# A change to a kernel

A Trainium2 kernel in Tile. Each change is traced through the code before it is run; then its result is given, and at the end why.

## The inputs

From the reference program:

~~~python
D_MODEL = 2048
BATCH = 1
SEQ = 512
DEPTH = 1
D_MIX = D_MODEL
GLA_HEADS = 4
GLA_DK = 64
GLA_DV = 128
GLA_GATE_RANK = 16
GLA_GATE_NORMALIZER = 16.0
HGRN_HEADS = 4
HGRN_DK = 128
HGRN_DV = 128
MLA_HEADS = 8
MLA_Q_RANK = 512
MLA_KV_RANK = 512
MLA_NOPE = 128
MLA_ROPE = 64
MLA_DV = 128
ROPE_THETA = 10000.0
D_FF = -(-8 * D_MODEL // (3 * 256)) * 256
CHUNK = 64
Q_BLOCK = 128
EPS = 1e-6
IN_SIZES = (
    GLA_HEADS * GLA_DK,
    GLA_HEADS * GLA_DK,
    GLA_HEADS * GLA_DV,
    GLA_GATE_RANK,
    GLA_HEADS * GLA_DV,
    HGRN_HEADS * HGRN_DK,
    HGRN_HEADS * HGRN_DK,
    HGRN_HEADS * HGRN_DV,
    HGRN_HEADS * HGRN_DV,
    MLA_Q_RANK,
    MLA_KV_RANK,
    MLA_ROPE,
)
D_IN = sum(IN_SIZES)
kernel_name = "hybrid_gla_hgrn2_mla_sandwich_trunk"
_first_inputs = setup_inputs
_narrow_inputs = setup_inputs
~~~

The reference program's inputs, by name, type and shape:

~~~text
x: float32 [1, 512, 2048]
positions: int32 [1, 512]
attn_pre_norm: float32 [1, 2048]
w_in: float32 [1, 2048, 4688]
gla_gate_w2: float32 [1, 16, 256]
gla_gate_b: float32 [1, 256]
gla_out_norm: float32 [1, 128]
hgrn_lb_logits: float32 [1, 512]
hgrn_out_norm: float32 [1, 128]
mla_q_norm: float32 [1, 512]
mla_wq_b: float32 [1, 512, 1536]
mla_kv_norm: float32 [1, 512]
mla_wkv_b: float32 [1, 512, 2048]
mla_out_norm: float32 [1, 1024]
w_out: float32 [1, 2048, 2048]
attn_post_norm: float32 [1, 2048]
ffn_pre_norm: float32 [1, 2048]
w_gate: float32 [1, 2048, 5632]
w_up: float32 [1, 2048, 5632]
w_down: float32 [1, 5632, 2048]
ffn_post_norm: float32 [1, 2048]
~~~

## The kernel

This version passes the check below. Parts that the changes do not touch are left out, as marked.

~~~python
from contextlib import ExitStack
import numpy as np
import concourse.bass as bass
import concourse.tile as tile
from concourse import mybir
F32 = mybir.dt.float32
F32R = mybir.dt.float32r
I32 = mybir.dt.int32
U8 = mybir.dt.uint8
AF = mybir.ActivationFunctionType
ALU = mybir.AluOpType
PSUM = bass.MemoryType.PSUM
P = 128
S = 512
D = 2048
KT = D // P
DFF = 5632
FT = DFF // P
EPS = 1e-6
NTT = S // P
NU = 62
NMIX = 15
NEXT = 22
NR = 3
NHU = 30
NEA = 8
NPRE = 24
NUNIT = FT
NLAST = 6
LOGEXP = "natural_log_exp_and_others"
NPOOL = 16
NWARM = 8
LEVELS = (64, 32, 16, 8, 4, 2, 1)
O_GQ, O_GK, O_GV, O_GLOW, O_GOUT = 0, 256, 512, 1024, 1040
O_HQ, O_HF, O_HI, O_HOUT = 1552, 2064, 2576, 3088
O_QC, O_KVC, O_KPE = 3600, 4112, 4624
C_PRE, C_POST, C_FFN = 0, 16, 32
C_MQ, C_MKV, C_MO = 48, 52, 56
C_GO, C_HO, C_LB, C_GB = 64, 65, 66, 70
C_INVF, C_SGN = 72, 73
NCC = 74
TWO_PI = 2.0 * np.pi
M23 = float(1.5 * 2 ** 23)
M34 = float(1.5 * 2 ** 34)
def _bits12(v):
    m, e = np.frexp(v)
    return float(np.ldexp(np.floor(m * 4096.0), e - 12))
# ... lines 48 to 50 left out
class Net:
    def __init__(self, tc, t, out):
        self.tc = tc
        self.nc = tc.nc
        self.t = t
        self.out = out
        self.uid = 0
    def nm(self, s):
        self.uid += 1
        return f"{s}{self.uid}"
    def u(self, dt=F32):
        return self.U.tile([P, 512], dt, tag="u", name=self.nm("u"))
    def mx(self, dt=F32):
        return self.M.tile([P, 512], dt, tag="m", name=self.nm("m"))
    def sm(self, n=4, dt=F32):
        return self.C.tile([P, 8], dt, tag="small", name=self.nm("sm"), bufs=20)[:, :n]
    def acc(self):
        return self.PA.tile([P, 512], F32, tag="acc", name=self.nm("acc"))
    def aux(self):
        return self.PX.tile([P, 512], F32, tag="aux", name=self.nm("aux"))
    def hp(self, off=40000):
        return self.tc.high_priority(off)
    def wload(self, src, n=1024):
        st = self.R.tile([P, 1024], F32, tag="ws", name=self.nm("ws"), bufs=NR)[:, :n]
        self.nc.sync.dma_start(st, src)
        return st
    def whi(self, st, n=1024):
        h = self.R.tile([P, 1024], F32R, tag="wh", name=self.nm("wh"), bufs=NR)[:, :n]
        self.nc.scalar.activation(h, st, AF.Copy)
        return h
    def wlo(self, st, h, n=1024, pool=0):
        nc = self.nc
        lo = self.R.tile([P, 1024], F32R, tag="wl", name=self.nm("wl"), bufs=NR)[:, :n]
        d = n - pool
        nc.vector.tensor_tensor(lo[:, :d], st[:, :d], h[:, :d], op=ALU.subtract)
        if pool:
            nc.gpsimd.tensor_tensor(lo[:, d:], st[:, d:], h[:, d:], op=ALU.subtract)
        return lo
    def wsplit(self, src, n=1024):
        with self.hp():
            st = self.wload(src, n)
            h = self.whi(st, n)
            return h, self.wlo(st, h, n)
    def mm3(self, ps, ah, al, bh, bl, start, stop):
        mm = self.nc.tensor.matmul
        mm(ps, lhsT=ah, rhs=bh, start=start, stop=False)
        mm(ps, lhsT=ah, rhs=bl, start=False, stop=False)
        mm(ps, lhsT=al, rhs=bh, start=False, stop=stop)
    def split(self, src, hi=None, lo=None, alloc=None):
        alloc = alloc or self.u
        hi = alloc(F32R) if hi is None else hi
        lo = alloc(F32R) if lo is None else lo
        self.nc.scalar.activation(hi, src, AF.Copy)
        self.nc.vector.tensor_tensor(lo, src, hi, op=ALU.subtract)
        return hi, lo
    def gemm_fm(self, w, blk, xs, evac, ps=None):
        nk = len(xs)
        ps = ps or [self.acc(), self.acc()]
# ... lines 109 to 116 left out
        with self.hp():
            for c in range(2):
                evac(c, ps[c])
    def gemm_tm(self, w, blk, xs, evac):
        nk = len(xs)
        ps = [self.acc() for _ in range(NTT)]
# ... lines 123 to 132 left out
        with self.hp():
            for tt in range(NTT):
                evac(tt, ps[tt])
    def rstd(self, ss, n, cols, eng=None):
        nc = self.nc
        eng = eng or nc.vector
        v = self.sm(cols)
        nc.vector.tensor_scalar(v, ss, 1.0 / n, EPS, op0=ALU.mult, op1=ALU.add)
        ii = self.sm(cols, I32)
        nc.vector.tensor_scalar(ii, v.bitcast(I32), 1, None, op0=ALU.logical_shift_right)
        y = self.sm(cols)
        nc.vector.tensor_scalar(y.bitcast(I32), ii, -1.0, 1597463007.0,
                                op0=ALU.mult, op1=ALU.add)
        w = self.sm(cols)
        eng.tensor_scalar(v, v, -0.5, None, op0=ALU.mult)
        for _ in range(3):
            eng.tensor_tensor(w, y, y, op=ALU.mult)
            eng.tensor_tensor(w, w, v, op=ALU.mult)
            if eng is nc.vector:
                eng.scalar_tensor_tensor(y, w, 1.5, y, op0=ALU.add, op1=ALU.mult)
            else:
                eng.tensor_scalar(w, w, 1.5, None, op0=ALU.add)
                eng.tensor_tensor(y, y, w, op=ALU.mult)
        return y
    def colsum(self, sqs, ps=None):
        ps = self.aux()[:, :NTT] if ps is None else ps
        for tt in range(NTT):
            for i, sq in enumerate(sqs):
                self.nc.tensor.matmul(ps[:, tt:tt + 1], lhsT=sq[:, tt * P:(tt + 1) * P],
                                      rhs=self.one, start=i == 0, stop=i == len(sqs) - 1)
        return ps
    def bcast(self, r):
        ps = self.aux()
        for tt in range(NTT):
            self.nc.tensor.matmul(ps[:, tt * P:(tt + 1) * P],
                                  lhsT=r[:, tt:tt + 1].broadcast_to([P, P]),
                                  rhs=self.ident, start=True, stop=True)
        return ps
    def colrms(self, sqs, n):
        return self.rstd(self.colsum(sqs), n, NTT)
    def run(self, ctx):
        tc, nc, t = self.tc, self.nc, self.t
        E = ctx.enter_context
        self.C = E(tc.tile_pool(name="cst", bufs=1))
        self.R = E(tc.tile_pool(name="ring", bufs=1))
        self.U = E(tc.tile_pool(name="uni", bufs=NU))
        self.PA = E(tc.tile_pool(name="pacc", bufs=4, space=PSUM))
        self.PX = E(tc.tile_pool(name="paux", bufs=4, space=PSUM))
        nc.scalar.preload_act_table_set(LOGEXP)
        self.consts()
        with tc.tile_pool(name="mix", bufs=NMIX) as self.M:
            c = lambda shape, dt, name: self.M.tile(shape, dt, name=name, bufs=1)
            self.rmask = c([P, 512], F32, "rmask")
            self.causal = c([P, 640], F32, "causal")
            self.w2 = c([P, 256], F32, "w2")
            self.rbx = c([P, 512], F32, "rbx")
            self.kph = c([P, 512], F32R, "kph")
            self.kpl = c([P, 512], F32R, "kpl")
            self.mixer()
        with tc.tile_pool(name="ec", bufs=1, reuse_waits="tile") as self.EC:
            self.wout()
        with tc.tile_pool(name="ext", bufs=NEXT, reuse_waits="tile") as self.M:
            self.down()
    def consts(self):
        nc, t = self.nc, self.t
        c = lambda shape, dt, name: self.C.tile(shape, dt, name=name)
        self.col = c([P, NCC], F32, "col")
        with self.hp():
            nc.sync.dma_start(self.col, t["cols"])
        self.ident = c([P, P], F32, "ident")
        self.one = c([P, 1], F32, "one")
        nc.gpsimd.memset(self.one, 1.0)
        self.lmask = c([P, 7 * 64], U8, "lmask")
    def g(self, i):
        return self.col[:, i:i + 1]
    def load_xk(self, k):
        nc, t = self.nc, self.t
        with self.hp():
            st = self.mx()
            nc.sync.dma_start(st, t["xT"][k])
            xh, xl = self.u(F32R), self.u(F32R)
            nc.scalar.activation(xh, st, AF.Copy, scale=self.g(C_PRE + k))
            nc.vector.scalar_tensor_tensor(xl, st, self.g(C_PRE + k), xh,
                                           op0=ALU.mult, op1=ALU.subtract)
            self.x.append((xh, xl))
        if k == 0:
            self.xss = st
            nc.scalar.activation(st, st, AF.Square)
        else:
            nc.scalar.activation(st, st, AF.Square)
            (nc.vector if k % 2 else nc.gpsimd).tensor_tensor(self.xss, self.xss, st, op=ALU.add)
    def wfirst(self, src):
        nc = self.nc
        r = [self.R.tile([P, 1024], dt, tag=tag, name=self.nm(tag), bufs=NR)
             for dt, tag in ((F32, "ws"), (F32R, "wh"), (F32R, "wl"))]
        for k in range(4):
            st, h, lo = (v[:, k * 256:(k + 1) * 256] for v in r)
            if k == 0:
                self.load_xk(0)
            with self.hp():
                nc.sync.dma_start(st, src[:, k * 256:(k + 1) * 256])
                nc.scalar.activation(h, st, AF.Copy)
                nc.vector.tensor_tensor(lo, st, h, op=ALU.subtract)
            if k:
                self.load_xk(k)
        return r[1], r[2]
    def first_blocks(self, w, evac):
# ... lines 240 to 246 left out
        ps = [[self.acc(), self.acc()] for _ in range(2)]
# ... lines 248 to 263 left out
        self.rx = self.C.tile([P, NTT], F32, name="rx")
# ... lines 265 to 278 left out
        wf, wt = t["wf"], t["wt"]
        def scaled(dst, fn=None, mul=None):
            def ev(c, ps):
                o = self.u()
                dst.append(o)
                if mul is None:
                    nc.vector.tensor_tensor(o, ps, self.rbx, op=ALU.mult)
                else:
                    nc.vector.scalar_tensor_tensor(o, ps, mul, self.rbx,
                                                   op0=ALU.mult, op1=ALU.mult)
                if fn is not None:
                    nc.scalar.activation(o, o, fn)
            return ev
        def tokmaj(dst, fn=AF.Copy):
            def ev(tt, ps):
                o = self.u()
                dst.append(o)
                nc.scalar.activation(o, ps, fn, scale=self.rx[:, tt:tt + 1])
            return ev
        hf, hq, hi, gk, gq, gv, qc, kvc = ([] for _ in range(8))
# ... lines 299 to 305 left out
        done = []
        def hgrn(h):
            k, b = self.hgrn_prep(h, hf[h])
            yield
            yield from self.gla_group(hq[h], k, b, 1.0, [(hi, h, 0, P, 4 + h)], done)
        def gla(p):
            b = self.gla_prep(p, kpe)
            yield
            yield from self.gla_group(gq[p], gk[p], b, 1.0 / 16.0,
                                      [(gv, 2 * p, 0, 64, 2 * p),
                                       (gv, 2 * p + 1, 64, 128, 2 * p + 1)], done)
        def weave(*gens):
            gens = list(gens)
            while gens:
                for g in list(gens):
                    if next(g, 0) == 0:
                        gens.remove(g)
# ... lines 323 to 350 left out
        def finish():
            for idx, o, r in done:
                sg = gates[2 + idx // 4]
                hs = slice(idx % 4 * P, (idx % 4 + 1) * P)
                for c in range(NTT):
                    cs = slice(c * P, (c + 1) * P)
                    nc.vector.scalar_tensor_tensor(o[:, cs], o[:, cs], r[:, c:c + 1],
                                                   sg[c][:, hs], op0=ALU.mult, op1=ALU.mult)
                y[idx] = o
# ... lines 360 to 366 left out
    def prep_lb(self):
        nc = self.nc
        lg = self.col[:, C_LB:C_LB + 4]
        c = lambda n: self.C.tile([P, 4], F32, name=n)
# ... lines 371 to 381 left out
        nc.vector.tensor_scalar(self.lbn, self.lba, -1.0, None, op0=ALU.mult)
    def softlog(self, src, bias=0.0):
        nc = self.nc
        l = self.mx()
        nc.scalar.activation(l, src, AF.Abs, bias=bias)
        nc.scalar.activation(l, l, AF.Exp, scale=-1.0)
        nc.scalar.activation(l, l, AF.Ln, bias=1.0)
        return l
    def scan(self, lg):
        b = self.mx()
        self.nc.vector.tensor_tensor_scan(b, self.rmask, lg, 0.0, op0=ALU.mult, op1=ALU.add)
        return b
    def hgrn_prep(self, h, x):
        nc = self.nc
        l = self.softlog(x)
        nc.vector.scalar_tensor_tensor(x, x, 0.0, l, op0=ALU.min, op1=ALU.subtract)
        nc.vector.tensor_scalar(x, x, self.lbc[:, h:h + 1], None, op0=ALU.add)
        l2 = self.softlog(x, self.lbn[:, h:h + 1])
        nc.vector.scalar_tensor_tensor(l, x, self.lba[:, h:h + 1], l2, op0=ALU.max, op1=ALU.add)
        b = self.scan(l)
        nc.scalar.activation(x, l, AF.Exp)
        nc.vector.tensor_scalar(x, x, -1.0, 1.0, op0=ALU.mult, op1=ALU.add)
        return x, b
    def low80(self):
        nc, t = self.nc, self.t
        ps = self.acc()
# ... lines 408 to 417 left out
    def gla_prep(self, p, low):
        nc = self.nc
        ps = self.aux()
        nc.tensor.matmul(ps, lhsT=self.w2[64:80, p * P:(p + 1) * P], rhs=low[64:80, :],
                         start=True, stop=True)
        z = self.mx()
        nc.scalar.activation(z, ps, AF.Identity, bias=self.g(C_GB + p))
        l = self.softlog(z)
        nc.vector.scalar_tensor_tensor(z, z, 0.0, l, op0=ALU.min, op1=ALU.subtract)
        return self.scan(z)
    def gla_group(self, q, k, b, esc, heads, done):
        nc = self.nc
        mm = nc.tensor.matmul
        nh = len(heads)
        A = []
# ... lines 433 to 445 left out
        for li, s in enumerate(LEVELS):
# ... lines 447 to 481 left out
            else:
                qt = self.M.tile([P, 256], F32, tag="qt", name=self.nm("qt"), bufs=4)
# ... lines 484 to 508 left out
        eb = self.sm(4)
        nc.vector.tensor_copy(eb, e.rearrange("p (c i) -> p c i", c=NTT)[:, :, P - 1])
        nc.gpsimd.tensor_tensor(e[:, P:], e[:, P:], q[:, P:], op=ALU.mult)
        ps = self.aux()
# ... lines 513 to 516 left out
        ps = self.aux()
# ... lines 518 to 521 left out
        st = self.mx()
# ... lines 523 to 529 left out
        ss = self.sm(NTT * nh)
        for hi, (v, vh, p0, p1, idx) in enumerate(heads):
# ... lines 532 to 548 left out
        for hi, (idx, o) in enumerate(res):
            done.append((idx, o, rs[:, hi * NTT:(hi + 1) * NTT]))
    def rope_tables(self):
# ... lines 552 to 554 left out
        V = nc.vector
# ... lines 556 to 572 left out
    def rope(self, x, p1, y):
        nc = self.nc
        xs = self.mx()
        for b in range(0, p1, 64):
            nc.scalar.copy(xs[b:b + 32], x[b + 32:b + 64])
            nc.scalar.copy(xs[b + 32:b + 64], x[b:b + 32])
        nc.gpsimd.tensor_tensor(xs[:p1], xs[:p1], self.sinT[:p1], op=ALU.mult)
        nc.vector.tensor_tensor(y[:p1], x[:p1], self.cosT[:p1], op=ALU.mult)
        nc.vector.tensor_tensor(y[:p1], y[:p1], xs[:p1], op=ALU.add)
    def rope_k(self, low):
        nc = self.nc
        y = self.mx()
        self.rope(low, 64, y)
        nc.scalar.copy(y[64:128], y[0:64])
        self.split(y, self.kph, self.kpl)
# ... lines 588 to 597 left out
        ps = self.bcast(self.colrms(sqs[:1], 512))
        for i, x in enumerate(xs):
            nc.vector.scalar_tensor_tensor(x, x, self.g(c0 + i), ps, op0=ALU.mult, op1=ALU.mult)
    def mla(self, qn, kvn, y):
        nc, t = self.nc, self.t
        mm = nc.tensor.matmul
        scale = (128 + 64) ** -0.5
        ssum = self.u()
        hd = {}
# ... lines 607 to 610 left out
                def ev_v(tt, ps):
                    o = self.u()
                    nc.scalar.copy(o, ps)
                    v.append(o)
# ... lines 615 to 675 left out
        def transp(s, nk):
            pt = self.aux()
            for c in range(0, nk, P):
                nc.tensor.transpose(pt[:, c:c + P], s[:, c:c + P], self.ident)
            pT = self.mx()
            nc.scalar.copy(pT[:, :nk], pt[:, :nk])
            return pT
# ... lines 683 to 712 left out
        NUN = 8 * NTT
# ... lines 714 to 732 left out
        self.ssum = ssum
    def wout_chunk(self, y, b, kc, ps, ts=slice(0, S)):
        wh, wl = self.wsplit(self.t["wo"][b, kc])
        for k4 in range(4):
            k = kc * 4 + k4
            yh, yl = y[k]
            for c in range(2):
                sl = slice(k4 * 256 + c * P, k4 * 256 + (c + 1) * P)
                self.mm3(ps[c][:, ts], wh[:, sl], wl[:, sl], yh[:, ts], yl[:, ts],
                         k % 8 == 0, k % 8 == 7)
# ... lines 743 to 760 left out
    def wout(self):
        tc, nc = self.tc, self.nc
        p2 = self.wps2
        self.ms = []
        with ExitStack() as ea:
            self.M = ea.enter_context(tc.tile_pool(name="ea", bufs=NEA, reuse_waits="tile"))
            with self.hp():
                for b in range(2):
                    for c in range(2):
                        m, q = self.u(), self.mx()
                        nc.scalar.copy(m, self.wps[b][c])
                        nc.vector.tensor_copy(q, p2[b][c])
                        self.ms.append(m)
                        p2[b][c] = q
            with tc.manual_schedule(engines={mybir.EngineType.PE, mybir.EngineType.DVE,
                                             mybir.EngineType.Activation, mybir.EngineType.Pool}):
                self.bridge(p2, ea)
    def ev(self):
        return self.EC.tile([P, 256], F32, tag="ev", name=self.nm("ev"), bufs=5)
    def gv(self):
        return self.EC.tile([P, 512], F32, tag="g", name=self.nm("g"), bufs=4)
    def bridge(self, q01, ea):
        tc, nc, t, y = self.tc, self.nc, self.t, self.y
        H = (slice(0, 256), slice(256, 512))
        tt_ = nc.vector.tensor_tensor
        x2d, hd, pcd = t["x2d"], t["hd"], t["pcd"]
        ss = self.C.tile([P, 16], F32, name="ss2")
        mss = self.mx()
        ps, rs, sqs = {}, {}, {}
        pre_, post, cur = {}, {}, [0]
        hq = lambda: self.M.tile([P, 256], F32, tag="hq", name=self.nm("hq"), bufs=12)
        rm = [self.EC.tile([P, 256], F32, name=f"rm{i}") for i in range(2)]
        r2 = [self.EC.tile([P, 256], F32, name=f"r2{i}") for i in range(2)]
        def at(d, i, f, *args):
            d.setdefault(i, []).append((f, args))
        def ocolsum():
            rs["o"] = self.colsum([self.ssum])
        def orstd():
            rs["o"] = self.rstd(rs["o"], 1024, NTT)
        def obcast():
            rs["o"] = self.bcast(rs["o"])
        def ocopy():
            self.rbm = self.u()
            nc.scalar.copy(self.rbm, rs["o"])
        def ofix(k):
            m, q = self.ms[k], q01[k // 2][k % 2]
            nc.gpsimd.tensor_tensor(q, q, self.rbm, op=ALU.mult)
            nc.gpsimd.tensor_tensor(m, m, q, op=ALU.add)
            sq = mss if k == 0 else q
            nc.scalar.activation(sq, m, AF.Square)
            if k:
                nc.gpsimd.tensor_tensor(mss, mss, sq, op=ALU.add)
        def wout_mm(b, kc, hf):
            def f(wh, wl):
                if kc % 2 == 0:
                    al = self.aux if kc else self.acc
                    ps[b, hf, kc // 2] = al()[:, :256], al()[:, :256]
                p = ps[b, hf, kc // 2]
                for k4 in range(4):
                    k = kc * 4 + k4
                    yh, yl = y[k]
                    for c in range(2):
                        sl = slice(k4 * 256 + c * P, k4 * 256 + (c + 1) * P)
                        self.mm3(p[c], wh[:, sl], wl[:, sl], yh[:, H[hf]], yl[:, H[hf]],
                                 k % 8 == 0, k % 8 == 7)
            return f
        def evac(b, hf):
            if hf == 0:
                self.ms += [self.u(), self.u()]
            m = [self.ms[2 * b + c][:, H[hf]] for c in range(2)]
            for c in range(2):
                tt_(m[c], ps[b, hf, 1][c], self.rbm[:, H[hf]], op=ALU.mult)
            for c in range(2):
                tt_(m[c], m[c], ps[b, hf, 0][c], op=ALU.add)
            sqs[b, hf] = []
            for c in range(2):
                sq = hq()
                nc.scalar.activation(sq, self.ms[2 * b + c][:, H[hf]], AF.Square)
                if b < 7:
                    nc.gpsimd.tensor_tensor(mss[:, H[hf]], mss[:, H[hf]], sq, op=ALU.add)
                sqs[b, hf].append(sq)
        def colsum(hf):
            p = self.aux()
            for i in range(2):
                tt = 2 * hf + i
                ws = [mss[:, tt * P:(tt + 1) * P]]
                ws += [q[:, i * P:(i + 1) * P] for q in sqs[7, hf]]
                for j, wq in enumerate(ws):
                    nc.tensor.matmul(p[:, i:i + 1], lhsT=wq, rhs=self.one,
                                     start=j == 0, stop=j == len(ws) - 1)
            rs[hf] = p[:, :2]
        def rstd(hf):
            rs[hf] = self.rstd(rs[hf], D, 2)
        def bcast(hf):
            p = self.aux()
            for i in range(2):
                nc.tensor.matmul(p[:, i * P:(i + 1) * P],
                                 lhsT=rs[hf][:, i:i + 1].broadcast_to([P, P]),
                                 rhs=self.ident, start=True, stop=True)
            rs[hf] = p[:, :256]
        def rcopy(dst, hf):
            nc.scalar.copy(dst[hf], rs[hf])
        xr = {}
        def xload(hf, k):
            xr[k] = hq()
            nc.sync.dma_start(xr[k], t["xT"][k][:, H[hf]])
        def xk(hf, k):
            m, x = self.ms[k][:, H[hf]], xr.pop(k)
            nc.vector.scalar_tensor_tensor(m, m, self.g(C_POST + k), rm[hf],
                                           op0=ALU.mult, op1=ALU.mult)
            nc.gpsimd.tensor_tensor(m, x, m, op=ALU.add)
        trp = {}
        def tr(kq, tt):
            p = trp[kq, tt] = self.aux()
            for k4 in range(4):
                nc.tensor.transpose(p[:, k4 * P:(k4 + 1) * P],
                                    self.ms[kq * 4 + k4][:, tt * P:(tt + 1) * P], self.ident)
        def trout(kq, tt):
            p = trp.pop((kq, tt))
            o, q = self.mx(), self.mx()
            nc.scalar.copy(o, p)
            nc.sync.dma_start(x2d[tt, kq], o)
            nc.scalar.activation(q, o, AF.Square, accum_out=ss[:, 4 * tt + kq:4 * tt + kq + 1])
        def rstd2(hf):
            r = self.sm(2)
            nc.vector.reduce_sum(r, ss[:, 8 * hf:8 * hf + 8].rearrange("p (t k) -> p t k", t=2),
                                 axis=mybir.AxisListType.X)
            rs[hf] = self.rstd(r, D, 2)
        A = {n: [None] * 8 for n in ("A11", "A12", "A22", "S1", "S2", "S3", "S4")}
        def asplit(n, k, x):
            a = A[n][k] = self.u(F32R)
            nc.scalar.activation(a[:, :256], x, AF.Copy)
            at(pre_, cur[0] + 1, tt_, a[:, 256:], x, a[:, :256], ALU.subtract)
        def uk(hf, k):
            m = self.ms[k][:, H[hf]]
            nc.vector.scalar_tensor_tensor(m, m, self.g(C_FFN + k), r2[hf],
                                           op0=ALU.mult, op1=ALU.mult)
            if hf == 0:
                asplit(("A11", "A12")[k // 8], k % 8, m)
# ... lines 900 to 920 left out
        def tmp():
            return self.EB.tile([P, 1024], F32, tag="wt", name=self.nm("wt"), bufs=4)
        def tdiff(u, o, a, b):
            d = un[u]
            d[o] = tmp()
            tt_(d[o], d[a], d[b], op=ALU.subtract)
        def early(u, n):
            if n < 3:
                un[u][SRC[n]] = self.wload(wgu[u, n - 1])
            elif n == 6:
                tdiff(u, "t2", "22", "t1")
            elif n == 7:
                tdiff(u, "t3", "22", "12")
            elif n == 3:
                tdiff(u, "t4", "t2", "21")
        def raws(u):
# ... lines 937 to 939 left out
            for q in (2, 3):
                st = self.EB.tile([P, 1024], F32, tag="wsx", name=self.nm("wsx"), bufs=3)
# ... lines 942 to 948 left out
        SRC = {1: "11", 2: "21", 6: "t2", 7: "t3", 5: "t1", 3: "22", 4: "t4"}
        KIND = {1: "A11", 2: "A12", 3: "S4", 4: "A22", 5: "S1", 6: "S2", 7: "S3"}
        def prod(u, n, pre):
            def f(wh, wl):
                cnt[0] += 1
                p = (self.acc if pre or cnt[0] % 2 else self.aux)()[:, :256]
                for k in range(8):
                    a, c = A[KIND[n]][k], slice(k * P, (k + 1) * P)
                    self.mm3(p, wh[:, c], wl[:, c], a[:, :256], a[:, 256:], k == 0, k == 7)
                un[u][n] = p
            return f
# ... lines 960 to 989 left out
        def hout(u):
            d = un[u]
            tt_(d["v"], d["v"], d["g"], op=ALU.mult)
            nc.sync.dma_start(hd[u], d["v"])
            un[u] = None
        items = [(lambda b=b, kc=kc: self.wload(t["wo"][b, kc]), wout_mm(b, kc, hf), 256)
                 for hf in range(2) for b in range(2, 8) for kc in range(4)]
        NB = 24
# ... lines 998 to 1001 left out
        for k in range(4):
            at(pre_, 5 + 2 * k, ofix, k)
        for hf in range(2):
            o = hf * NB
            for b in range(2, 8):
                at(pre_, o + 4 * (b - 2) + 5, evac, b, hf)
            z = o + NB
            at(post, z + 1, colsum, hf)
            at(pre_, z + 3, rstd, hf)
            at(post, z + 4, bcast, hf)
            at(pre_, z + 6, rcopy, rm, hf)
            for k in range(KT):
                at(pre_, z + 4 + k // 2, xload, hf, k)
                at(pre_, z + 6 + k // 2, xk, hf, k)
            for kq in range(4):
                for tt in range(2):
                    at(post, z + 9 + 2 * kq, tr, kq, 2 * hf + tt)
                    at(pre_, z + 10 + 2 * kq, trout, kq, 2 * hf + tt)
            at(pre_, z + 17, rstd2, hf)
            at(post, z + 17 + hf, bcast, hf)
            at(pre_, z + 19 + hf, rcopy, r2, hf)
            if hf == 0:
                for k in range(KT):
                    at(pre_, z + 19 + k // 2, uk, hf, k)
            else:
                for k in range(8):
                    at(pre_, z + 20 + 3 * k, uk, hf, k)
                    at(pre_, z + 20 + 3 * k, uk, hf, k + 8)
                    at(pre_, z + 21 + 3 * k, spair, k, 0)
                    at(pre_, z + 22 + 3 * k, spair, k, 1)
        for u0 in range(0, NPRE, 4):
            for n in (1, 2):
                for u in range(u0, min(u0 + 4, NPRE)):
                    i = len(items)
                    items.append((lambda u=u, n=n: self.wload(wgu[u, n - 1]), prod(u, n, True), 256))
                    at(pre_, i + 1, pevac, u, n, True)
        npre = len(items)
        tops = {}
        for u in (*range(NPRE, NUNIT), *range(NPRE)):
            for n in ((6, 7, 5, 3, 4) if u < NPRE else (1, 2, 6, 7, 5, 3, 4)):
                i = len(items)
                if n == 6:
                    at(tops, i - 2, raws, u)
                    at(tops, i - 1, tdiff, u, "t1", "12", "11")
                at(tops, i, early, u, n)
                items.append((lambda u=u, n=n: un[u][SRC[n]], prod(u, n, False), 0))
                at(pre_, i + 1, pevac, u, n, False)
            at(pre_, i + 2, hout, u)
        srcs, his, los = [], [], []
        nt = 0
        for i in range(len(items) + 2):
            cur[0] = i
            n = min(i + 3, len(items))
            while len(srcs) < n:
                srcs.append(items[len(srcs)][0]())
            while len(his) < n:
                his.append(self.whi(srcs[len(his)]))
            for f, args in sorted(pre_.get(i, ()), key=lambda v: v[0] is not rcopy):
                f(*args)
            if i + 5 == npre:
                nt = npre - 2
                ea.close()
                self.EB = ea.enter_context(tc.tile_pool(name="eb", bufs=1, reuse_waits="tile"))
            while nt and nt <= i + 3:
                for f, args in tops.get(nt, ()):
                    f(*args)
                nt += 1
            while len(los) < n:
                j = len(los)
                los.append(self.wlo(srcs[j], his[j], 1024, items[j][2] if j > NPOOL else 0))
            if i < len(items):
                items[i][1](his[i], los[i])
                his[i] = los[i] = srcs[i] = None
            for f, args in post.get(i, ()):
                f(*args)
    def down(self):
        nc, t = self.nc, self.t
        hs = []
        def load(k):
            h = self.u() if k < NHU else self.mx()
            nc.sync.dma_start(h, t["hd"][k])
            hs.append(h)
        for k in range(4):
            load(k)
        gr, x2 = [], {}
        def loads():
            for i in range(4):
                gr.append(self.u())
                nc.scalar.dma_start(gr[i], t["grow"][:, i * 512:(i + 1) * 512].broadcast_to([P, 512]))
            for tt in range(NTT):
                for c in range(4):
                    x2[tt, c] = self.u()
                    nc.scalar.dma_start(x2[tt, c], t["x2d"][tt, c])
        fg, ssc = {}, {}
        def evac(p, tt, ps):
            if p == 0:
                ssc[tt] = self.C.tile([P, 4], F32, name=f"ssc{tt}")
            for c in range(2):
                cc = p * 2 + c
                f = self.u()
                nc.scalar.activation(f, ps[c], AF.Square, accum_out=ssc[tt][:, cc:cc + 1])
                nc.vector.tensor_tensor(f, ps[c], gr[cc], op=ALU.mult)
                fg[tt, cc] = f
        for p in range(2):
            ps = {tt: (self.acc(), self.aux()) for tt in range(NTT)}
            nlast = NLAST if p else 0
            for k in range(FT - nlast):
                wh, wl = self.wsplit(t["wd"][p, k])
                if p == 0 and k + 4 < FT:
                    load(k + 4)
                with self.hp():
                    hh, hl = self.split(hs[k], alloc=self.mx if p or k > 16 else self.u)
                if p == 0 and k == 24:
                    loads()
                for tt in range(NTT):
                    ts = slice(tt * P, (tt + 1) * P)
                    for c in range(2):
                        cs = slice(c * 512, (c + 1) * 512)
                        self.mm3(ps[tt][c], hh[:, ts], hl[:, ts], wh[:, cs], wl[:, cs],
                                 k == 0, k == FT - 1)
            if not p:
                for tt in range(NTT):
                    evac(p, tt, ps[tt])
                continue
            last = []
            for k in range(FT - nlast, FT):
                with self.hp():
                    st = self.wload(t["wd"][p, k])
                    last.append((self.split(hs[k], alloc=self.mx), [self.split(st[:, :512]),
                                                     self.split(st[:, 512:])]))
            for tt in range(NTT):
                ts = slice(tt * P, (tt + 1) * P)
                for i, ((hh, hl), w) in enumerate(last):
                    for c in range(2):
                        self.mm3(ps[tt][c], hh[:, ts], hl[:, ts], *w[c], False, i == nlast - 1)
                evac(p, tt, ps[tt])
                ss = self.sm(1)
                nc.vector.reduce_sum(ss, ssc[tt], axis=mybir.AxisListType.X)
                r = self.rstd(ss, D, 1)
                for cc in range(4):
                    nc.vector.scalar_tensor_tensor(fg[tt, cc], fg[tt, cc], r, x2[tt, cc],
                                                   op0=ALU.mult, op1=ALU.add)
                    nc.sync.dma_start(self.out[tt * P:(tt + 1) * P, cc * 512:(cc + 1) * 512],
                                      fg[tt, cc])
def _fm(w, cols=None):
    if cols is not None:
        w = w[:, cols]
    k, n = w.shape
    return np.ascontiguousarray(
        w.reshape(k // 512, 4, P, n // 256, 256).transpose(3, 0, 2, 1, 4)
    ).reshape(n // 256, k // 512, P, 1024)
def _tm(w, cols):
    w = w[:, cols]
    k, n = w.shape
    return np.ascontiguousarray(
        w.reshape(k // 256, 2, P, n // 512, 512).transpose(3, 0, 2, 1, 4)
    ).reshape(n // 512, k // 256, P, 1024)
def _r(a, n):
    return np.arange(a, a + n)
def _layout(i):
    f = {k: np.asarray(v) for k, v in i.items()}
    a = {}
    a["xT"] = np.ascontiguousarray(
        f["x"][0].T).reshape(KT, P, S)
    w = f["w_in"][0]
    a["wf"] = _fm(w, np.concatenate([
        _r(O_HF, 512), _r(O_HQ, 512), _r(O_GK, 256), _r(O_GQ, 256),
        _r(O_QC, 512), _r(O_KVC, 512)]))
    a["wt"] = _tm(w, np.concatenate([_r(O_HI, 512), _r(O_GV, 512), _r(O_GOUT, 512),
                                     _r(O_HOUT, 512)]))
    a["w80"] = np.ascontiguousarray(
        w[:, np.concatenate([_r(O_KPE, 64), _r(O_GLOW, 16)])]
        .reshape(2, 8, P, 80).transpose(0, 2, 1, 3)).reshape(2, P, 640)
    q = f["mla_wq_b"][0]
    kv = f["mla_wkv_b"][0]
    a["wqr"] = np.ascontiguousarray(
        q[:, np.concatenate([_r(192 * h + 128, 64) for h in range(8)])]
        .reshape(4, P, 4, P).transpose(2, 1, 0, 3)).reshape(4, P, 512)
    a["wqk"] = _fm(np.concatenate(
        [m[:, c] for h in range(8) for m, c in ((q, _r(192 * h, 128)), (kv, _r(256 * h, 128)))],
        axis=1))
    a["wkvv"] = _tm(kv, np.concatenate([_r(256 * h + 128, 128) for h in range(8)]))
    a["wo"] = _fm(f["w_out"][0])
    a["wgu"] = np.ascontiguousarray(np.stack([f["w_gate"][0], f["w_up"][0]])
                                    .reshape(2, 2, 8, P, FT, P).transpose(4, 0, 1, 3, 2, 5)
                                    ).reshape(FT, 4, P, 1024)
    a["wd"] = np.ascontiguousarray(
        f["w_down"][0].reshape(FT, P, 2, 1024).transpose(2, 0, 1, 3))
    a["w2"] = np.ascontiguousarray(f["gla_gate_w2"][0])
    a["pos"] = np.ascontiguousarray(f["positions"].reshape(1, S))
    a["grow"] = np.ascontiguousarray(f["ffn_post_norm"].reshape(1, D))
    T = lambda n: f[n][0].reshape(-1, P).T
    invf = np.float32(10000.0) ** (-np.arange(0, 64, 2, dtype=np.float32) / np.float32(64.0))
    sgn = np.where(np.arange(P) % 64 < 32, -1.0, 1.0).astype(np.float32)
    a["cols"] = np.ascontiguousarray(np.concatenate([
        T("attn_pre_norm"), T("attn_post_norm"), T("ffn_pre_norm"), T("mla_q_norm"),
        T("mla_kv_norm"), T("mla_out_norm"), T("gla_out_norm"), T("hgrn_out_norm"),
        T("hgrn_lb_logits"), T("gla_gate_b"), np.tile(invf, 4)[:, None], sgn[:, None]], axis=1))
# ... lines 1200 to 1202 left out
    a["lmask"] = np.concatenate(
        [((j // (2 * s) == ii // s) & (j % (2 * s) < s)).astype(np.int32) for s in LEVELS], axis=1)
    a["rmask"] = np.ascontiguousarray(np.broadcast_to(
        (np.arange(S) % P != 0).astype(np.float32), (P, S)))
    a["causal"] = np.where(np.arange(640)[None, :] - 384 <= j, 0.0, -1e30).astype(np.float32)
    return a
def kernel(**inputs):
    import concourse.bacc as bacc
    from concourse.bass_utils import run_bass_kernel_spmd
    arrays = _layout(inputs)
    nc = bacc.Bacc("TRN2", target_bir_lowering=False, num_devices=1)
    t = {n: nc.dram_tensor(n + "_in", v.shape, mybir.dt.from_np(v.dtype),
                           kind="ExternalInput").ap() for n, v in arrays.items()}
    for n, shape in (("x2d", (4, 4, P, 512)), ("hd", (FT, P, 512)), ("pcd", (NPRE, 2, P, 256))):
        t[n] = nc.dram_tensor(n, shape, F32, kind="Internal").ap()
    out = nc.dram_tensor("out_y", (S, D), F32, kind="ExternalOutput").ap()
    with tile.TileContext(nc, schedule_with_timeline_sim=True) as tc, ExitStack() as ctx:
        Net(tc, t, out).run(ctx)
    r = run_bass_kernel_spmd(nc, [{n + "_in": v for n, v in arrays.items()}], core_ids=[0])
    return r.results[0]["out_y"].reshape(1, S, D)
~~~

## The check

Each version is built for the chip and then run in the instruction-level simulator with its race detector on. The run must end, and the outputs must be finite and agree with the reference within bounds. A version can fail by a data race, a semaphore race, a deadlock, NaN or inf, wrong values, a read of memory that it has not written, or a refusal by the build. The simulator fills memory that was never written with NaN and refuses most reads of bytes that still belong to an earlier tile. Tile gives a tile its slot at its first write; tiles of one tag take their slots in the order in which the code first writes them, while other ready work may be reordered; a deadlock over slots is found when the kernel is built. The race detector takes semaphore waits and drains, with what follows from them, as order. Queue order serves between TensorE's matmuls and transposes, except in the row-tile case below; on another engine it does not order a compute instruction's write after an earlier compute instruction's read, whatever the distance. It also counts as data races, when nothing orders them, two engines on one PSUM bank and 32-partition quadrant, reads included; two matmuls from different row tiles of one tiling mode into one bank and quadrant; and two Pool instructions in which different Q7 cores both read or both write the same 16 partitions, the cores being counted from each operand's start partition. A wait on an engine's compute instruction covers its earlier compute instructions. Most reads of SBUF or PSUM bytes last written under another tensor's name are refused, padding included.

## Change 1, to the kernel above

~~~diff
--- before.py
+++ after.py
@@ -20,13 +20,10 @@
 NTT = S // P
 NU = 62
 NMIX = 15
-NEXT = 22
 NR = 3
-NHU = 30
 NEA = 8
 NPRE = 24
 NUNIT = FT
-NLAST = 6
 LOGEXP = "natural_log_exp_and_others"
 NPOOL = 16
 NWARM = 8
@@ -191,8 +188,6 @@
             self.mixer()
         with tc.tile_pool(name="ec", bufs=1, reuse_waits="tile") as self.EC:
             self.wout()
-        with tc.tile_pool(name="ext", bufs=NEXT, reuse_waits="tile") as self.M:
-            self.down()
     def consts(self):
         nc, t = self.nc, self.t
         c = lambda shape, dt, name: self.C.tile(shape, dt, name=name)
@@ -1047,6 +1042,7 @@
                 items.append((lambda u=u, n=n: un[u][SRC[n]], prod(u, n, False), 0))
                 at(pre_, i + 1, pevac, u, n, False)
             at(pre_, i + 2, hout, u)
+        self.down_items(items, pre_, post, tops, at)
         srcs, his, los = [], [], []
         nt = 0
         for i in range(len(items) + 2):
@@ -1074,75 +1070,192 @@
                 his[i] = los[i] = srcs[i] = None
             for f, args in post.get(i, ()):
                 f(*args)
-    def down(self):
+    def down_items(self, items, pre_, post, tops, at):
         nc, t = self.nc, self.t
-        hs = []
-        def load(k):
-            h = self.u() if k < NHU else self.mx()
-            nc.sync.dma_start(h, t["hd"][k])
-            hs.append(h)
-        for k in range(4):
-            load(k)
-        gr, x2 = [], {}
-        def loads():
+        base = len(items)
+        duos = [NPRE + 4 * d for d in range((FT - NPRE) // 4)] + [4 * d for d in range(NPRE // 4)]
+        chunks = [duos[i:i + 2] for i in range(0, len(duos), 2)]
+        nchunk = len(chunks)
+        S, raw, W = {}, {}, {}
+        acc = {}
+        bank = {}
+        gr, x2, ssc = {}, {}, {}
+        D, G = nc.vector, nc.gpsimd
+        def sload(d):
+            r = raw[d] = {}
+            for n, e, hs in (("11", 0, 0), ("21", 0, 256), ("22", 1, 256), ("12", 1, 0)):
+                r[n] = self.u()
+                nc.sync.dma_start(
+                    r[n].rearrange("p (k s) -> p k s", k=2),
+                    t["hd"][d + e:d + 4:2].rearrange("k p s -> p k s")[:, :, hs:hs + 256])
+        def ssum13(d):
+            r = raw[d]
+            r["S1"] = self.u()
+            G.tensor_tensor(r["S1"], r["21"], r["22"], op=ALU.add)
+            G.tensor_tensor(r["21"], r["11"], r["21"], op=ALU.subtract)
+            r["S3"] = r.pop("21")
+        def ssum2(d):
+            r = raw[d]
+            G.tensor_tensor(r["11"], r["S1"], r["11"], op=ALU.subtract)
+            r["S2"] = r.pop("11")
+        def ssum4(d):
+            r = raw[d]
+            G.tensor_tensor(r["S2"], r["12"], r["S2"], op=ALU.subtract)
+            r["S4"] = r.pop("S2")
+        KEY = {"A11": "11", "A12": "12", "A22": "22", "S1": "S1", "S2": "S2", "S3": "S3",
+               "S4": "S4"}
+        def conv(d, kind):
+            src = raw[d][KEY[kind]]
+            S[d, kind] = self.split(src)
+        ORDER = (1, 5, 6, 3, 7, 4, 2)
+        KIND = {1: "A11", 2: "A12", 3: "S4", 4: "A22", 5: "S1", 6: "S2", 7: "S3"}
+        SRC = {1: "11", 2: "21", 3: "22", 4: "t4", 5: "t1", 6: "t2", 7: "t3"}
+        ROW = {"11": (0, 0), "12": (0, 1), "21": (1, 0), "22": (1, 1)}
+        TAG = {"11": "wt", "21": "wt", "12": "wsx", "22": "ws"}
+        def wtile(tag):
+            if tag == "ws":
+                return self.R.tile([P, 1024], F32, tag="ws", name=self.nm("ws"), bufs=NR)
+            return self.EB.tile([P, 1024], F32, tag=tag, name=self.nm(tag),
+                                bufs={"wt": 4, "wsx": 3}[tag])
+        def load(c, p, d, q):
+            st = W[c, p, d, q] = wtile(TAG[q])
+            nc.sync.dma_start(st, t["wd"][p, duos.index(d), ROW[q][0] * 2 + ROW[q][1]])
+        def tsum(c, p, d, n):
+            w = lambda q: W[c, p, d, q]
+            if n == 5:
+                o = w("11") if len(chunks[c]) > 1 else wtile("wt")
+                D.tensor_tensor(o, w("12"), w("11"), op=ALU.subtract)
+                W[c, p, d, "t1"] = o
+            elif n == 6:
+                o = w("11")
+                D.tensor_tensor(o, w("22"), w("t1"), op=ALU.subtract)
+                W[c, p, d, "t2"] = o
+            elif n == 7:
+                G.tensor_tensor(w("12"), w("22"), w("12"), op=ALU.subtract)
+                W[c, p, d, "t3"] = w("12")
+            else:
+                D.tensor_tensor(w("t2"), w("21"), w("t2"), op=ALU.subtract)
+                W[c, p, d, "t4"] = w("t2")
+        def prod(c, p, n, d):
+            def f(wh, wl):
+                if (c, p, n) == (0, 0, 1):
+                    bank["X"] = [self.acc(), self.acc()]
+                    bank["Z"] = [self.acc(), self.acc()]
+                if c == 0 and n == 2 and d == chunks[0][0]:
+                    bank[p] = [self.aux(), self.aux()]
+                ps = bank["X" if n in (1, 6, 7) else p if n == 2 else "Z"]
+                hi, lo = S[d, KIND[n]]
+                first = d == chunks[c][0] and (n in (1, 5, 4) or (n == 2 and c == 0))
+                last = d == chunks[c][-1]
+                for tt in range(2):
+                    for j in range(2):
+                        a = slice(j * 256 + tt * P, j * 256 + (tt + 1) * P)
+                        w = slice(j * 512, (j + 1) * 512)
+                        mm = lambda l, r, st, sp: nc.tensor.matmul(
+                            ps[tt], lhsT=l[:, a], rhs=r[:, w], start=st, stop=sp,
+                            skip_group_check=True)
+                        mm(hi, wh, first and j == 0, False)
+                        mm(hi, wl, False, False)
+                        mm(lo, wh, False, last and j == 1)
+            return f
+        EV = {1: ("C11",), 5: ("C22",), 6: ("C12",), 3: ("C12",), 7: ("C22", "C21"), 4: ("C21",)}
+        def evac(c, p, n):
+            ps = bank["X" if n in (1, 6, 7) else "Z"]
+            for name in EV[n]:
+                for tt in range(2):
+                    a = acc.get((p, name, tt))
+                    if a is None:
+                        a = acc[p, name, tt] = self.u()
+                        nc.scalar.copy(a, ps[tt])
+                    elif p and n != 7:
+                        g = self.gv()
+                        nc.scalar.copy(g, ps[tt])
+                        G.tensor_tensor(a, a, g, op=ALU.add)
+                    else:
+                        D.tensor_tensor(a, ps[tt], a, op=ALU.add)
+        def tail_loads():
             for i in range(4):
-                gr.append(self.u())
-                nc.scalar.dma_start(gr[i], t["grow"][:, i * 512:(i + 1) * 512].broadcast_to([P, 512]))
-            for tt in range(NTT):
-                for c in range(4):
-                    x2[tt, c] = self.u()
-                    nc.scalar.dma_start(x2[tt, c], t["x2d"][tt, c])
-        fg, ssc = {}, {}
-        def evac(p, tt, ps):
-            if p == 0:
-                ssc[tt] = self.C.tile([P, 4], F32, name=f"ssc{tt}")
-            for c in range(2):
-                cc = p * 2 + c
-                f = self.u()
-                nc.scalar.activation(f, ps[c], AF.Square, accum_out=ssc[tt][:, cc:cc + 1])
-                nc.vector.tensor_tensor(f, ps[c], gr[cc], op=ALU.mult)
-                fg[tt, cc] = f
-        for p in range(2):
-            ps = {tt: (self.acc(), self.aux()) for tt in range(NTT)}
-            nlast = NLAST if p else 0
-            for k in range(FT - nlast):
-                wh, wl = self.wsplit(t["wd"][p, k])
-                if p == 0 and k + 4 < FT:
-                    load(k + 4)
-                with self.hp():
-                    hh, hl = self.split(hs[k], alloc=self.mx if p or k > 16 else self.u)
-                if p == 0 and k == 24:
-                    loads()
-                for tt in range(NTT):
-                    ts = slice(tt * P, (tt + 1) * P)
-                    for c in range(2):
-                        cs = slice(c * 512, (c + 1) * 512)
-                        self.mm3(ps[tt][c], hh[:, ts], hl[:, ts], wh[:, cs], wl[:, cs],
-                                 k == 0, k == FT - 1)
-            if not p:
-                for tt in range(NTT):
-                    evac(p, tt, ps[tt])
-                continue
-            last = []
-            for k in range(FT - nlast, FT):
-                with self.hp():
-                    st = self.wload(t["wd"][p, k])
-                    last.append((self.split(hs[k], alloc=self.mx), [self.split(st[:, :512]),
-                                                     self.split(st[:, 512:])]))
-            for tt in range(NTT):
-                ts = slice(tt * P, (tt + 1) * P)
-                for i, ((hh, hl), w) in enumerate(last):
-                    for c in range(2):
-                        self.mm3(ps[tt][c], hh[:, ts], hl[:, ts], *w[c], False, i == nlast - 1)
-                evac(p, tt, ps[tt])
-                ss = self.sm(1)
-                nc.vector.reduce_sum(ss, ssc[tt], axis=mybir.AxisListType.X)
-                r = self.rstd(ss, D, 1)
+                gr[i] = self.u()
+                nc.sync.dma_start(gr[i], t["grow"][:, i * 512:(i + 1) * 512].broadcast_to([P, 512]))
+            for tt in (2, 3, 0, 1):
                 for cc in range(4):
-                    nc.vector.scalar_tensor_tensor(fg[tt, cc], fg[tt, cc], r, x2[tt, cc],
-                                                   op0=ALU.mult, op1=ALU.add)
-                    nc.sync.dma_start(self.out[tt * P:(tt + 1) * P, cc * 512:(cc + 1) * 512],
-                                      fg[tt, cc])
+                    x2[tt, cc] = self.u()
+                    nc.sync.dma_start(x2[tt, cc], t["x2d"][tt, cc])
+        def stat(p, name, tt, eng=None):
+            f = acc[p, name, tt]
+            row, col = int(name[1]) - 1, int(name[2]) - 1
+            tok, cc = 2 * row + tt, 2 * col + p
+            if tok not in ssc:
+                ssc[tok] = self.C.tile([P, 4], F32, name=f"ssc{tok}")
+            if name == "C11":
+                D.tensor_tensor(f, bank[p][tt], f, op=ALU.add)
+            sq = self.gv()
+            nc.scalar.activation(sq, f, AF.Square, accum_out=ssc[tok][:, cc:cc + 1])
+            (eng or G).tensor_tensor(f, f, gr[cc], op=ALU.mult)
+        def final(tok):
+            ss = self.sm(1)
+            D.reduce_sum(ss, ssc[tok], axis=mybir.AxisListType.X)
+            r = self.rstd(ss, D_, 1)
+            row, tt = tok // 2, tok % 2
+            for cc in range(4):
+                f = acc[cc % 2, f"C{row + 1}{cc // 2 + 1}", tt]
+                D.scalar_tensor_tensor(f, f, r, x2[tok, cc], op0=ALU.mult, op1=ALU.add)
+                nc.sync.dma_start(self.out[tok * P:(tok + 1) * P, cc * 512:(cc + 1) * 512], f)
+        D_ = 2048
+        for d in chunks[0]:
+            at(pre_, base - 16, sload, d)
+        steps = {"A11": -10, "S1": -7, "S2": -4, "S4": 0, "S3": 2, "A22": 5, "A12": 8}
+        for k, d in enumerate(chunks[0]):
+            at(pre_, base - 13 + k, ssum13, d)
+            at(pre_, base - 8 + k, ssum2, d)
+            at(pre_, base - 2 + k, ssum4, d)
+            for kind, o in steps.items():
+                at(pre_, base + o + k, conv, d, kind)
+        for c, ds in enumerate(chunks):
+            nd = len(ds)
+            for p in range(2):
+                b0 = len(items)
+                lead = {"11": -6, "12": -5, "22": -4, "21": 1}
+                for q, o in lead.items():
+                    for k, d in enumerate(ds):
+                        at(pre_, b0 + o + k, load, c, p, d, q)
+                for o, n in enumerate(ORDER):
+                    for k, d in enumerate(ds):
+                        i = len(items)
+                        if n in (5, 6, 4):
+                            at(tops, i, tsum, c, p, d, n)
+                        elif n == 7:
+                            at(tops, i - 2, tsum, c, p, d, n)
+                        items.append((lambda c=c, p=p, d=d, n=n: W[c, p, d, SRC[n]],
+                                      prod(c, p, n, d), 0))
+                    if n in EV:
+                        at(pre_, len(items), evac, c, p, n)
+                if c + 1 < nchunk:
+                    nx = chunks[c + 1]
+                    for k, d in enumerate(nx):
+                        if p == 0:
+                            at(pre_, b0 + 2 + k, sload, d)
+                            at(pre_, b0 + 8 + 2 * k, ssum13, d)
+                        else:
+                            at(pre_, b0 + 2 + k, ssum2, d)
+                            at(pre_, b0 + 6 + k, ssum4, d)
+                            for o, n in enumerate(ORDER):
+                                at(pre_, b0 + 2 * o + k, conv, d, KIND[n])
+        end = len(items)
+        at(pre_, end - 15, tail_loads)
+        done = {0: ("C12", "C22", "C21", "C11")}
+        for k, name in enumerate(done[0]):
+            for tt in range(2):
+                at(pre_, end - 6 + k, stat, 0, name, tt)
+        for name, o in (("C12", -2), ("C22", -1), ("C21", 0)):
+            for tt in range(2):
+                at(pre_, end + o, stat, 1, name, tt)
+        for tok in (2, 3):
+            at(pre_, end, final, tok)
+        for tt in range(2):
+            at(pre_, end + 1, stat, 1, "C11", tt, D)
+        for tok in (0, 1):
+            at(pre_, end + 1, final, tok)
 def _fm(w, cols=None):
     if cols is not None:
         w = w[:, cols]
@@ -1185,8 +1298,10 @@
     a["wgu"] = np.ascontiguousarray(np.stack([f["w_gate"][0], f["w_up"][0]])
                                     .reshape(2, 2, 8, P, FT, P).transpose(4, 0, 1, 3, 2, 5)
                                     ).reshape(FT, 4, P, 1024)
+    order = [NPRE + 4 * d for d in range((FT - NPRE) // 4)] + [4 * d for d in range(NPRE // 4)]
     a["wd"] = np.ascontiguousarray(
-        f["w_down"][0].reshape(FT, P, 2, 1024).transpose(2, 0, 1, 3))
+        f["w_down"][0].reshape(FT // 4, 2, 2, P, 2, 2, 512)[[k // 4 for k in order]]
+        .transpose(5, 0, 2, 4, 3, 1, 6)).reshape(2, FT // 4, 4, P, 1024)
     a["w2"] = np.ascontiguousarray(f["gla_gate_w2"][0])
     a["pos"] = np.ascontiguousarray(f["positions"].reshape(1, S))
     a["grow"] = np.ascontiguousarray(f["ffn_post_norm"].reshape(1, D))
~~~

### Trace

1. The hunks in order.
 - Constants: `NEXT`, `NHU` and `NLAST` go; only the old `down` used them.
 - `run`: the `ext` pool and `self.down()` go.
 - `bridge`: `self.down_items(items, pre_, post, tops, at)` is called before the item loop, so the down products become items inside `tc.manual_schedule(engines={PE, DVE, Activation, Pool})`.
 - `down_items`: touches tags `u` (62 slots), `ws` (3), `wt` (4), `wsx` (3), `g` (4) and `small`; banks `acc` (4) and `aux` (4); DRAM `hd`, `wd`, `grow`, `x2d`, `out`.
 - `_layout`: `wd` becomes (2, 11, 4, 128, 1024).

2. Layout of `wd`. `order` is 24,28,32,36,40,0,4,...,20, and `k // 4` gives 6..10,0..5, the same sequence as `duos`. After `reshape(11,2,2,P,2,2,512)` the axes are (d, a, b, P, column half, p, 512), and the transpose gives (p, d, b, half, P, a, 512). Quadrant index `ROW[0]*2+ROW[1]` is b*2+half, and a is the 512-wide half `w = slice(j*512, ...)`. `sload` reads `hd[d+e:d+4:2]`, the blocks d+e and d+e+2, so j matches a and e matches b. At d=40, e=1 the blocks are 41 and 43, in bounds. The layout agrees.

3. Are the `hd` rows written before they are read? Chunk 0 holds duos 24 and 28, read at base-16. Units 24..43 come first, followed by 120 items of units 0..23, so their `hout` is far earlier. Unit 23's `hout` runs at base+1. Duo 0 is read in chunk 1 (base+30), duo 20 later still. Closed.

4. `u` slots. The arrays in `A` take 7*8 = 56. A11 and A12 are last read by unit 43, so at base-16 there are 40 live plus 8 from `sload` = 48. `ssum13` makes 50; A11 splits 54; S1 splits 58; raw S1 is then finished. S2 splits at base-4 and base-3 follow item base-5, the last reader of `A["S2"]`, so 8 slots return. Steady state: 28 halves, 2 to 4 overlapping, 10 raws and 16 `acc` tiles, about 58 of 62. Tail: 16 + 14 + 4 + 20 = 54. These counts fit; `pevac` is left out.

5. In-place sums. Is `11` overwritten before its low half is made? Loop timing: at iteration i, the source and `whi` of item i+2 come first, then `pre_[i]`, then `tops[i+3]`, then `wlo` of item i+2. With two duos, `tsum` 5 for k=0 is tops[b0+2], iteration b0-1, while `wlo` of item b0 is at b0-2. Closed. With one duo, `tsum` 5 is tops[b0+1], iteration b0-2, ahead of that `wlo`; the branch `if len(chunks[c]) > 1 else wtile("wt")` takes a separate tile. `tsum` 6 comes at b0+1 against `wlo` of t1 at b0. `tsum` 4 at b0+7 follows `21`, loaded at b0+1 and b0+2. All values are in order.

6. PSUM. Bank X sums products 1,6,7; Z sums 5,3 and then restarts at 4; product 2 holds two aux banks per p. C11=1+2, C12=1+6+5+3, C22=1+6+7+5 and C21=1+6+7+4 match `EV` with the sums formed. `first` has `j == 0`, so start is set once per bank and group. Totals are 4 acc and 4 aux. No fault in this arithmetic.

7. Tag `wt` at the junction. Its four slots belong both to `tmp()` in the old units and to `load` of quadrant "11" (`TAG = {"11": "wt", ...}`), same pool `self.EB`, same tag. Unit 23 has items n=6,7,5,3,4 at base-5, -4, -3, -2, -1. By `at(tops, i - 1, tdiff, u, "t1", ...)` and `early`:
 - t1: tops[base-6], iteration base-9.
 - t2: tops[base-5], iteration base-8.
 - t3: tops[base-4], iteration base-7.
 - t4: `n == 3`, tops[base-2], iteration base-5.
 The `wlo` reads: t2 (item base-5) at iteration base-7, t3 (item base-4) at base-6, t1 (item base-3) at base-5, after that iteration's tops. t2 is read once more by t4 itself, `tdiff(u, "t4", "t2", "21")`.

8. The new loads. `lead = {"11": -6, ...}` with `at(pre_, b0 + o + k, load, ...)` and b0=base puts duo 24's "11" at iteration base-6 and duo 28's at base-5, in `pre_`, ahead of tops.
 - Iteration base-6: t1, t2, t3 and 11(24) are live: four.
 - Later in base-6 the `wlo` of t3 frees one.
 - Iteration base-5, `pre_`: 11(28) is the next tile of the tag to be written and takes t3's slot. Live: t1, t2, 11(24), 11(28).
 - Iteration base-5, tops: `tt_(d[o], d[a], d[b], op=ALU.subtract)` writes t4, a fifth tile.

9. Can any of the four be freed before t4?
 - t1 needs its `wlo`. Item base-3 has third field 0, so all of it is `nc.vector.tensor_tensor`, and the code places it after t4 on DVE. DVE is in the `manual_schedule` set, so it stays behind.
 - t2 is an input of t4.
 - 11(24) is read by `whi`/`wlo` of item base at iteration base-2, and again by `tsum`; its `wlo` is also behind t4 on DVE.
 - 11(28) is read by `wlo` of item base+1 at base-1, behind t4 too.
 Might t4 take its slot before 11(28)? Tiles of one tag are first written in code order and the load comes first, so no. The left-out `raws` could only add a `wt` user, not remove one. Each of the four waits on t4 or on DVE work behind it: a cycle.

10. Did the old kernel avoid this? Without the loads, t4 was the fourth tile at base-5, and the next unit's t1 came one iteration later, after t1's `wlo`. Four slots sufficed exactly; the two early loads exceed that by one.

11. Same tag later. In a two-duo block, t1, t2 and t4 reuse the "11" tile, so DVE never asks for a new `wt` slot. The next block's "11" loads are DMAs that only wait for t4's `wlo` at b0+8 and b0+9. In the one-duo block the extra t1 is asked for at b0-2, beside one "11" and the previous block's tiles, whose `wlo`s are by then issued except perhaps for its final "21"; that fits four. `wsx` and `ws` are requested only by DMA writers and just wait.

12. Weighing. Indices, layout, in-place order and the `u` count hold. The one fault is the fifth `wt` tile at iteration base-5: it needs a slot that only later DVE instructions release, in an engine order that is fixed. It holds on every schedule and should appear while the kernel is built, before any value is computed. The forecast is a slot deadlock; the remaining doubt is how strictly the manual order binds.

Verdict before the run: it deadlocks (chance of passing: 12 in 100).

### Result

The version deadlocked.

~~~text
DeadlockException: Deadlock detected!
Tile ws3232_18936 (needed by I-18937, InstDMACopy from kernel.py::1122) is waiting for a slot of tag 'ws' of pool 'ring' (bufs=3); all of that tag's slots are held by ws3105_18308, ws3146_18538, ws3153_18575.
Tile wsx3225_18907 (needed by I-18908, InstDMACopy from kernel.py::1122) is waiting for a slot of tag 'wsx' of pool 'eb' (bufs=3); all of that tag's slots are held by wsx3104_18306, wsx3137_18495, wsx3145_18536.
Tile wt3138_18497 (needed by I-18498, InstTensorTensor from kernel.py::921) is waiting for a slot of tag 'wt' of pool 'eb' (bufs=4); all of that tag's slots are held by wt3114_18351, wt3119_18385, wt3132_18460, wt3136_18493.
If the tiles on a line above must be live at the same time, raise bufs= for their tag or give some of them another tag.
  line 1334, in kernel: with tile.TileContext(nc, schedule_with_timeline_sim=True) as tc, ExitStack() as ctx:
~~~

## Trying a fix

Steps 8 and 9 found it: `wt3138` is t4, written on line 921; `wt3114`, `wt3119`, `wt3132`, `wt3136` are t1, t2, 11(24), 11(28). The `ws` and `wsx` lines follow from that stall. Separately, `prod` replaces banks X and Z at duo 28, losing duo 24's product.

~~~diff
--- before.py
+++ after.py
@@ -1139,5 +1139,5 @@
         def prod(c, p, n, d):
             def f(wh, wl):
-                if (c, p, n) == (0, 0, 1):
+                if (c, p, n, d) == (0, 0, 1, chunks[0][0]):
                     bank["X"] = [self.acc(), self.acc()]
                     bank["Z"] = [self.acc(), self.acc()]
@@ -1216,5 +1216,5 @@
             for p in range(2):
                 b0 = len(items)
-                lead = {"11": -6, "12": -5, "22": -4, "21": 1}
+                lead = {"11": -5, "12": -5, "22": -4, "21": 1}
                 for q, o in lead.items():
                     for k, d in enumerate(ds):
~~~

With lead -5, 11(28) comes at base-4, after t4, so t4 can take t3's slot. Both sources still arrive before `whi` asks for them, and no buffer is added. The guard on `d` keeps duo 24's product in bank X, which would otherwise be lost once the build succeeds. Risks: the four `wt` slots fit exactly, and `pevac` and the tail have not yet run. Chance of passing: 72 in 100.

The patched version passed the check.

The run confirms that the patched version passes; it was not run on a chip. The patch cures the slot cycle and gives up one iteration of lead for the "11" loads in every block, though by the printed code only the block with `b0 == base` needed it. An offset changed for that block alone should then do as well. The two hunks ran together, so neither is proven alone; the guard on `d` rests on the code.

## Why change 1 failed

The rule follows from the check: a tag's slots go in code order of first write, so no write may need a slot that is freed only by work held behind it, whether by a fixed engine order, as here, or by a wait on it. Before the change, by the printed users of the tag, at most three `wt` tiles were live at once, one below `bufs=4`. For the banks, every matmul of a group must write the tile that the group's first matmul, the one with `start`, wrote.

On a chip. The build stops while the instructions are being ordered, so no program exists and nothing reaches a chip.

The trace in hindsight. The forecast was right; steps 7 to 9 decided it.
- Step 10, "t4 was the fourth tile": t3's `wlo` is at base-6, so t4 was the third live tile; three plus two loads is five. By the printed users of the tag one slot was spare, so "Four slots sufficed exactly" is false too.
- Step 3, "(base+30)": duo 0 belongs to chunk 2 and is indeed loaded during chunk 1, but its `sload` is at base+31; base+30 is duo 40's.
- Step 1, "only the old `down` used them": `NEXT` was used in `run`, for the `ext` pool.
- Step 6, "start is set once per bank and group" and "No fault", and step 12, "The one fault": `(c, p, n) == (0, 0, 1)` holds for duos 24 and 28, and duo 28 begins its new bank X without `start`. By the code duo 24's product would be lost; no run reached that, since the patched version has the guard. "Totals are 4 acc" is short for the same reason: X is taken twice, so six `acc` tiles are written over the four slots.

The doubt over how strictly the manual order binds is settled: the build stopped on it.

To carry over. When new loads take a tag that an older software pipeline still uses under a manual schedule, list the live tiles in order of first write at the junction, and check that no write needs a slot freed only by work held behind it, on its own engine or by a wait on it.
